# A change to a kernel

A Trainium2 kernel in raw Bass. Each change is traced through the code before it is run; then its result is given, and at the end why.

## The inputs

From the reference program:

~~~python
D_MODEL = 1024
BATCH = 1
SEQ = 1024
DEPTH = 1
HEAD_DIM = 64
N_HEADS = D_MODEL // HEAD_DIM
N_HEADS_SB = N_HEADS // 2
N_HEADS_DIL = N_HEADS - N_HEADS_SB
D_SB = N_HEADS_SB * HEAD_DIM
D_DIL = N_HEADS_DIL * HEAD_DIM
D_IN = 3 * D_SB + 3 * D_DIL
D_FF = 2816
DILATED_PATTERNS = ((128, 1), (512, 4), (2048, 16))
BLOCK = 128
ROPE_THETA = 10000.0
RMS_EPS = 1e-6
HALF_STEP = 0.5
kernel_name = 'hybrid_stickbreak_dilated_macaron'
_drawn_inputs = setup_inputs
def setup_inputs(seed: int = 0) -> dict:
    key = jax.random.key(seed)
    ks = jax.random.split(key, 16)
    def normal(k, shape, scale):
        return jax.random.normal(k, shape, jnp.float32) * scale
    def gain(k, shape):
        return 1.0 + 0.02 * jax.random.normal(k, shape, jnp.float32)
    dm, df = D_MODEL ** -0.5, D_FF ** -0.5
    return {
        'x': normal(ks[0], (BATCH, SEQ, D_MODEL), 1.0),
        'ffn1_norm': gain(ks[1], (DEPTH, D_MODEL)),
        'ffn1_w_gate': normal(ks[2], (DEPTH, D_MODEL, D_FF), dm),
        'ffn1_w_up': normal(ks[3], (DEPTH, D_MODEL, D_FF), dm),
        'ffn1_w_down': normal(ks[4], (DEPTH, D_FF, D_MODEL), df),
        'mix_norm': gain(ks[5], (DEPTH, D_MODEL)),
        'w_in': normal(ks[6], (DEPTH, D_MODEL, D_IN), dm),
        'sb_out_norm': gain(ks[7], (DEPTH, D_SB)),
        'dil_out_norm': gain(ks[8], (DEPTH, D_DIL)),
        'w_out': normal(ks[9], (DEPTH, D_MODEL, D_MODEL), dm),
        'ffn2_norm': gain(ks[10], (DEPTH, D_MODEL)),
        'ffn2_w_gate': normal(ks[11], (DEPTH, D_MODEL, D_FF), dm),
        'ffn2_w_up': normal(ks[12], (DEPTH, D_MODEL, D_FF), dm),
        'ffn2_w_down': normal(ks[13], (DEPTH, D_FF, D_MODEL), df),
        'final_norm': gain(ks[14], (D_MODEL,)),
    }
def setup_inputs(seed=0):
    import zlib
    import numpy as np
    out = dict(_drawn_inputs(seed))
    spreads = {}
    factors = {'ffn1_norm': 5.052,
     'sb_out_norm': 5.703,
     'dil_out_norm': 5.956,
     'ffn2_norm': 8.0,
     'final_norm': 2.873}
    for name, (base, spread) in spreads.items():
        noise = np.random.default_rng([zlib.crc32(name.encode()), seed]).standard_normal(out[name].shape)
        drawn = base * np.exp(spread * noise) if base else spread * noise
        out[name] = jnp.asarray(drawn.astype(out[name].dtype))
    for name, factor in factors.items():
        out[name] = (out[name] * factor).astype(out[name].dtype)
    return out
~~~

## The kernel

This version passes the check below. Parts that the changes do not touch are left out, as marked.

~~~python
from contextlib import ExitStack
import numpy as np
import concourse.bass as bass
from concourse import mybir
F32 = mybir.dt.float32
F32R = mybir.dt.float32r
ALU = mybir.AluOpType
ACT = mybir.ActivationFunctionType
P = 128
SEQ = 1024
D = 1024
DFF = 2816
HEAD = 64
HALF = 512
TT = SEQ // P
KT = D // P
CH = 2
PAIRS = 4
GROUP = D // 2
EPS = 1e-6
SCALE = HEAD ** -0.5
NEG = -1e30
class Norm:
    def __init__(self, sem, tag, b, gain, xn_hi, xn_lo):
        self.b, self.gain, self.xn_hi, self.xn_lo = b, gain, xn_hi, xn_lo
        self.square_root = sem(f"{tag}_sum_of_squares_and_root")
        self.rstd = sem(f"{tag}_rstd")
# ... lines 28 to 53 left out
    def turn(self, pe, r, bank, read=0):
        b, half, f = self.b, r // 2, 4 * (r % 2)
# ... lines 56 to 65 left out
        half, f = r // 2, 4 * (r % 2)
# ... lines 67 to 71 left out
        half, f = r // 2, 4 * (r % 2)
# ... lines 73 to 81 left out
NP = DFF // (2 * P)
# ... lines 83 to 86 left out
RING = 8
# ... lines 88 to 93 left out
DOWN = ((H11, "w00", 0, True, (0, 0)), (H21, "w10", 4, True, (0, 0)), (HS2, T2_AT, 0, False, (0, 1)),
# ... lines 95 to 99 left out
def ffn_block(nc, b, sem, tag, weights, norm, next_norm, t, scratch, x_src, store, load_x=False, next_weights=None,
              final_gain=None):
# ... lines 102 to 105 left out
        raw = (b.w_raw, t.up_raw)
# ... lines 107 to 142 left out
        w_sum, w_hi_done, w_split = sem(f"{tag}_w_sum"), sem(f"{tag}_w_hi_done"), sem(f"{tag}_w_split")
# ... lines 144 to 150 left out
        y_added = sem(f"{tag}_y_added")
        stored = sem(f"{tag}_stored")
# ... lines 153 to 156 left out
        block = ctx.enter_context(nc.Block())
# ... lines 158 to 629 left out
STEPS = 8
SB_KIND, DIL_KIND = 0, 1
HALVES = 6
Q, K, V = 0, 1, 2
PRODUCTS = ((Q, 0), (K, 0), (Q, 1), (K, 1), (V, 0), (V, 1))
ROTATED = 4
ROTATE_BEHIND = 1
UNITS = ((3, 2), (3, 2), (3, 3, 2), (3, 3, 2), (3, 3, 2, 0), (3, 3, 2, 0), (2, 2, 1, 0, 0), (0, 0, 1, 0, 0))
ENDS = {next(s for s in range(STEPS) if sum(map(sum, UNITS[:s + 1])) >= KT * (j + 1)): j for j in range(HALVES)}
# ... lines 639 to 644 left out
def bank_count(s):
    return sum(banks_of(u) for u in range(s))
BANKS = bank_count(STEPS)
# ... lines 648 to 665 left out
def v_turned_in(it, kind, s, project):
    if s == 0:
        return it, kind, 1
    if s == STEPS - 1 and project:
        return it + (kind + 1) // 2, (kind + 1) % 2, 0
    return None
# ... lines 672 to 697 stand in the diff
        w_loaded = [sem(f"w_loaded{i}") for i in range(2)]
        w_hi_done, w_split = sem("w_hi_done"), sem("w_split")
# ... lines 700 to 702 left out
        rot_cos, rot_sin, rot_sum = (sem(f"rot_{n}") for n in ("cos", "sin", "sum"))
        rot_hi_done, rot_split = sem("rot_hi_done"), sem("rot_split")
        z_ready = sem("z_ready")
        gates_ready, products_ready, sb_weights = sem("gates_ready"), sem("products_ready"), sem("sb_weights")
        dil_max, dil_negmax, dil_exp, dil_inv, dil_weights = (
# ... lines 708 to 718 stand in the diff
        values = b.ps[:, BANK_PV, :].rearrange("p (a n c) -> p a n c", a=2, n=2)
        def n_keys(s):
# ... lines 721 to 727 left out
        def pair_of(it, kind, ahead):
            k = kind + ahead
# ... lines 730 to 735 stand in the diff
                n = 3 * kind + piece
                slot = n % 2
                first = address(sp, (6 * it + n) * P)
# ... lines 739 to 747 stand in the diff
                    for part in range(2):
                        src = head * HEAD + part * 32
                        dst = head * HEAD + (1 - part) * 32
                        sp.dma_start(rot_swap[j % 2][dst:dst + 32, :], qk_raw[j % 2][src:src + 32, :]
                                     ).then_inc(rot_swapped[j % 2], 16)
            def store_part(it, kind, part):
                cols = slice(part * HALF, (part + 1) * HALF)
                sp.wait_ge(o_copied, 1 + STEPS * run(it, kind) + 4 * part + 4)
                for head in range(2):
                    first = address(sp, kind * GROUP + it * P + head * HEAD)
                    sp.dma_start(o_dram[bass.ds(first, HEAD), cols], o_stage[:, head, cols]
                                 ).then_inc(o_stored[part], 16)
            def one_run(it, kind, project=True, more=True):
                it1, kind1 = pair_of(it, kind, 1)
                it2, kind2 = pair_of(it, kind, 2)
                if project:
                    load_weights(it1, kind1, V)
                if kind1 == DIL_KIND:
                    swap_halves(it1, kind1, 0)
                    swap_halves(it1, kind1, 1)
                if more:
                    load_weights(it2, kind2, Q)
# ... lines 770 to 787 stand in the diff
            sp.sem_inc(w_loaded[1], 16)
            load_weights(0, 0, V)
            sp.wait_ge(b.x_stored, 16 * TT)
# ... lines 791 to 795 left out
            sp.sem_inc(o_stored[0], 32)
            sp.sem_inc(o_stored[1], 32)
            with sp.Fori(0, PAIRS - 1) as it:
# ... lines 799 to 807 stand in the diff
                for a in range(2):
                    nk = n_keys(s)
                    beta = weight[s % 2][a][:, SEQ - nk:SEQ]
                    pool.wait_ge(products_ready, 2 * STEPS * it + 2 * s + a + 1)
                    pool.tensor_tensor(beta, beta, stay[s % 2][a][:, SEQ - nk + 1:SEQ + 1], ALU.mult
                                       ).then_inc(sb_weights, 1)
            def split_weights(it, kind, piece):
                n = 3 * kind + piece
                slot = n % 2
# ... lines 817 to 819 left out
            def rotate_cos(it, j):
# ... lines 821 to 824 left out
                pool.tensor_tensor(rot_out[:, :], qk_raw[j % 2][:, :], cos_sb[:, half * HALF:(half + 1) * HALF],
                                   ALU.mult).then_inc(rot_cos, 1)
            def projected_lo(it, j):
                piece, half = PRODUCTS[j]
                cols = slice(half * HALF, (half + 1) * HALF)
# ... lines 830 to 866 stand in the diff
                if j == 2:
# ... lines 868 to 872 left out
            with pool.Fori(0, PAIRS - 1) as it:
# ... lines 874 to 880 stand in the diff
                n = 3 * kind + piece
                slot = n % 2
                act.wait_ge(w_loaded[slot], 16 * (3 * it + n // 2 + 1))
# ... lines 884 to 922 left out
            def projected(it, kind, j, bank=BANK_PROJ):
                piece, half = PRODUCTS[j]
                cols = slice(half * HALF, (half + 1) * HALF)
# ... lines 926 to 928 left out
                else:
                    if kind == DIL_KIND:
                        act.wait_ge(rot_split, 1 + ROTATED * it + j - (j > 0))
                    if kind == SB_KIND and (j > 1 or not (isinstance(it, int) and it == 0)):
                        act.wait_ge(sb_split, ROTATED * it + j - (j > 0))
                    act.activation(qk_raw[j % 2][:, :], b.ps[:, bank, :], ACT.Copy).then_inc(proj_free, 1)
                if piece != V and kind == SB_KIND:
                    act.wait_ge(proj_free, 1 + HALVES * run(it, kind) + j + 1)
                    act.activation(qk_hi[kind][piece][:, cols], qk_raw[j % 2][:, :], ACT.Copy).then_inc(sb_hi_done, 1)
# ... lines 938 to 946 stand in the diff
                act.activation(qk_hi[DIL_KIND][piece][:, half * HALF:(half + 1) * HALF], rot_out[:, :],
                               ACT.Copy).then_inc(rot_hi_done, 1)
            def values_low(it, kind, s):
                act.wait_ge(pv_ready, 4 + BANKS * run(it, kind) + bank_count(s + 1))
                act.activation(o_low[:, :, :], values[HEAD:P, :, 0, :], ACT.Copy
                               ).then_inc(o_low_done, 1)
            def step(it, kind, s, project=True, last=False):
                it1, kind1 = pair_of(it, kind, 1)
                nit, nkind, ns = (it, kind, s + 1) if s < STEPS - 1 else (it1, kind1, 0)
                ahead = not (last and s == STEPS - 1)
                leads = nkind == SB_KIND
                if ahead and leads:
                    elementwise(nit, nkind, ns, 0)
                if v_turned_in(it, kind, s, project):
                    i = turn_index(s, -1, True)
                    v_hi_part(*v_turned_in(it, kind, s, project), 1 + TURNS * run(it, kind) + i, BANK_TURN + i % 2)
                for j in range(banks_of(s)):
                    if project and ends_before(s, j):
                        projected(it1, kind1, ENDS[s])
                    weights_hi(it, kind, s, j, project)
                    if values_done(it, kind, s, j):
                        values_low(*values_done(it, kind, s, j))
                    if ahead and not leads and j == 0:
# ... lines 970 to 975 stand in the diff
                    projected(it1, kind1, ENDS[s])
                if project and s == 0:
                    split_weights(it1, kind1, K)
                if project and ENDS.get(s) == 2:
# ... lines 980 to 989 stand in the diff
            norm.hi_part(act, 2, 0)
            for j in range(HALVES):
# ... lines 992 to 1010 left out
        def _(dve):
# ... lines 1012 to 1086 left out
            def step(it, kind, s, project=True, last=False):
                it1, kind1 = pair_of(it, kind, 1)
                nit, nkind, ns = (it, kind, s + 1) if s < STEPS - 1 else (it1, kind1, 0)
                ahead = not (last and s == STEPS - 1)
                rot = None
                if project and kind1 == DIL_KIND and ENDS.get(s - 1, HALVES) < ROTATED:
                    rot = (it1, ENDS[s - 1])
                leads = nkind == DIL_KIND
                if ahead and leads:
                    elementwise(nit, nkind, ns, 0)
                if v_turned_in(it, kind, s, project):
                    i = turn_index(s, -1, True)
                    v_lo_part(*v_turned_in(it, kind, s, project), 1 + TURNS * run(it, kind) + i, BANK_TURN + i % 2)
                for j in range(banks_of(s)):
                    weights_lo(it, kind, s, j, project)
                    if values_done(it, kind, s, j):
                        values_out(*values_done(it, kind, s, j))
                    if ahead and not leads and j == 0:
                        elementwise(nit, nkind, ns, 0)
                    if ahead and j == (0 if leads else min(1, banks_of(s) - 1)):
# ... lines 1107 to 1119 stand in the diff
            norm.lo_part(dve, 2, 0)
            for j in range(HALVES):
                if j == 0:
# ... lines 1123 to 1128 stand in the diff
                for a in range(2):
                    ones = dve.memset(stay[s][a][:, SEQ:SEQ + 1], 1.0)
            ones.then_inc(tables_ready, 1)
# ... lines 1132 to 1141 left out
        def _(pe):
# ... lines 1143 to 1220 left out
            def values_behind(it, kind, s, j, n):
                bank = banks_back(it, kind, s, j, n)
                if bank:
                    it0, kind0, s0, _ = bank
                    weighted_values(*bank, not (isinstance(it0, int) and it0 == PAIRS - 1 and kind0 == DIL_KIND))
            def step(it, kind, s, proj=True, last=False):
                it1, kind1 = pair_of(it, kind, 1)
                nit, nkind, ns = (it, kind, s + 1) if s < STEPS - 1 else (it1, kind1, 0)
                if not (last and s == STEPS - 1):
                    scores(nit, nkind, ns)
                if v_turned_in(it, kind, s, proj):
                    i = turn_index(s, -1, True)
                    turn_v(*v_turned_in(it, kind, s, proj), BANK_TURN + i % 2, 1 + TURNS * run(it, kind) + i - 1)
# ... lines 1234 to 1246 stand in the diff
            pe.sem_inc(proj_free, 1)
            pe.sem_inc(proj_ready, 1)
            pe.sem_inc(pv_ready, 4)
            pe.sem_inc(o_copied, 1)
            pe.sem_inc(rot_split, 1)
# ... lines 1252 to 1270 left out
def stage_free(it, kind, s):
    v_turn = not (isinstance(it, int) and it == PAIRS - 1 and kind == DIL_KIND)
    if s < 2:
        n = turn_index(s + STEPS - 2, banks_of(s + STEPS - 2) - 1, True) + 1 - TURNS
    else:
        n = turn_index(s - 2, banks_of(s - 2) - 1, v_turn) + 1
# ... lines 1277 to 1436 stand in the diff
    def __init__(self, sb, work=None):
        self.work = sb("work", [P, TT * D]) if work is None else work
        self.xr_hi, self.xr_lo = (sb(f"x_operands_{n}", [P, 3, 4, HALF], F32R) for n in ("hi", "lo"))
        self.wr_hi, self.wr_lo = (sb(f"w_ring_{n}", [P, 4, HALF], F32R) for n in ("hi", "lo"))
# ... lines 1441 to 1443 left out
def constants():
    half = HEAD // 2
    inv_freq = np.float32(10000.0) ** (-np.arange(half, dtype=np.float32) / np.float32(half))
    ang = (np.arange(SEQ, dtype=np.float32)[None, :] * inv_freq[:, None]).astype(np.float32).astype(np.float64)
    cos, sin = np.cos(ang).astype(np.float32), np.sin(ang).astype(np.float32)
# ... lines 1449 to 1453 left out
    mask = np.stack([neg[row], neg[row + HEAD], ident[row], ident[row + HEAD]], axis=1)
# ... lines 1455 to 1458 left out
    log_count = np.where(count > 0, np.log(np.maximum(count, 1.0)) / SCALE, NEG).astype(np.float32)
    return {"ident_c": ident, "mask_c": mask, "log_count_c": log_count, "cos_c": cos_rows, "sin_c": sin_rows}
def build(nc, a, out):
    x_dram = nc.dram_tensor("x_between", [SEQ, D], F32, kind="Internal").ap()
    o_dram = nc.dram_tensor("o_between", [D, SEQ], F32, kind="Internal").ap()
    with ExitStack() as ctx:
        def sem(name):
            return ctx.enter_context(nc.semaphore(name))
        def sb(name, shape, dt=F32):
            return ctx.enter_context(nc.sbuf_tensor(name, shape, dt))
        b = Buffers()
        b.ps = ctx.enter_context(nc.psum_tensor("banks", [P, 8, HALF], F32))
        b.ident = sb("ident_sb", [P, P])
        gains = sb("gains_sb", [P, 4, KT])
        b.eps, b.sumsq, b.root, b.rstd = sb("eps", [P, 1]), sb("sumsq", [P, TT]), sb("root", [P, TT]), sb("rstd", [P, TT])
        b.scaled = sb("scaled_rows", [P, 4, D])
        b.w_raw = sb("w_raw", [P, CH, KT, P])
        b.w_hi = [sb(f"w_hi{t}", [P, KT, P], F32R) for t in range(CH)]
        b.w_lo = [sb(f"w_lo{t}", [P, KT, P], F32R) for t in range(CH)]
        b.first_pair = [sb(f"first_{n}", [P, KT, SEQ], F32R) for n in ("hi", "lo")]
# ... lines 1479 to 1482 left out
        mix_norm = Norm(sem, "mix_norm", b, gains[:, 1, :], *b.first_pair)
        ffn2_norm = Norm(sem, "ffn2_norm", b, gains[:, 3, :], None, None)
        final_norm = Norm(sem, "final_norm", b, None, None, None)
        scratch = (nc.dram_tensor("h_operands", [NP, P, 7, HALF], F32, kind="Internal").ap(),
                   nc.dram_tensor("down_operands", [NP, P, 2, 2, HALF], F32, kind="Internal").ap())
        with ExitStack() as first:
# ... lines 1489 to 1504 stand in the diff
    import concourse.bacc as bacc
    from concourse.bass_utils import run_bass_kernel_spmd as run
# ... lines 1507 to 1515 left out
        "mix_norm": feature_tiles(i["mix_norm"]),
# ... lines 1517 to 1533 left out
~~~

## The check

Each version is built for the chip and then run in the instruction-level simulator with its race detector on. The run must end, and the outputs must be finite and agree with the reference within bounds. A version can fail by a data race, a semaphore race, a deadlock, NaN or inf, wrong values, a read of memory that it has not written, or a refusal by the build. The simulator fills memory that was never written with NaN and refuses most reads of bytes that still belong to an earlier tile.

## Change 1, to the kernel above

~~~diff
--- before.py
+++ after.py
@@ -672,26 +672,51 @@
 def units_between(s, j):
     start = sum(map(sum, UNITS[:s])) + sum(UNITS[s][:j])
     return start, start + UNITS[s][j]
-def heads_block(nc, b, sem, norm, w_in, mask, log_count, cos, sin, o_dram, w_out, group_gain):
+OUT_TILES = 4
+OUT_SUMS = ((0, 1, 2), (3, 4), (5, 6), (7,))
+SUMS_IN_SLOT = {9: 0, 18: 1}
+SUMS_BEHIND = {15: 2, 19: 3}
+FIRST_SLOT = 10
+IN_SLOTS = BANKS - FIRST_SLOT
+TILE_IN_SLOT = {3: 0, 4: 1, 6: 2, 8: 3, 14: 4, 18: 5}
+PRODUCTS_OUT = 4 * TT
+def slot_of(s, j):
+    return bank_count(s) + j
+def heads_block(nc, outer, b, sem, norm, w_in, mask, log_count, cos, sin, o_dram, w_out, group_gain, x_dram):
     with ExitStack() as ctx:
         def sb(name, shape, dt=F32):
             return ctx.enter_context(nc.sbuf_tensor(f"heads_{name}", shape, dt))
-        cos_sb, sin_sb = sb("cos", [P, SEQ]), sb("sin", [P, SEQ])
+        with ExitStack() as early:
+            def until_last_run(name, shape, dt=F32):
+                return early.enter_context(nc.sbuf_tensor(f"heads_{name}", shape, dt))
+            stay = [[until_last_run(f"stay{s}{a}", [P, SEQ + 1]) for a in range(2)] for s in range(2)]
+            cos_sb, sin_sb = until_last_run("cos", [P, SEQ]), until_last_run("sin", [P, SEQ])
+            mask_f, mask_r = until_last_run("mask_f", [P, 4, P]), until_last_run("mask_r", [P, 4, P], F32R)
+            rot_swap = [until_last_run(f"rot_swap{i}", [P, HALF]) for i in range(2)]
+            qk_raw = [until_last_run(f"qk_raw{i}", [P, HALF]) for i in range(2)]
+            rot_out = until_last_run("rot_out", [P, HALF])
+            v_turned = until_last_run("v_feature_major", [P, HALF])
+            sb_hi = [until_last_run(f"{n}_hi0", [P, SEQ], F32R) for n in "qk"]
+            sb_lo = [until_last_run(f"{n}_lo0", [P, SEQ], F32R) for n in "qk"]
+            sb_v = until_last_run("v_both0", [P, TT, 2, P], F32R)
+        b.x_second = outer.enter_context(nc.sbuf_tensor("x_second", [P, TT * D], F32))
+        b.x = b.x_second[:, :].rearrange("p (t d) -> p t d", d=D)
+        o_raw, o_sq = [sb(f"o_raw{i}", [P, KT, P]) for i in range(2)], sb("o_sq", [P, 2, KT // 2, P])
+        o_hi = [sb(f"o_hi{i}", [P, KT, P], F32R) for i in range(2)] + b.w_hi
+        o_lo = [sb(f"o_lo{i}", [P, KT, P], F32R) for i in range(2)] + b.w_lo
+        o_fold = sb("o_fold", [P, OUT_TILES, 2, P])
+        sb("pad", [P, 8])
+        unit = sb("ones", [P, 1])
+        root, rstd = sb("root", [P, 2 * TT]), sb("rstd", [P, 2 * TT])
         log_count_sb = sb("log_count", [P, SEQ])
-        mask_f = sb("mask_f", [P, 4, P])
         wt = sb("wt", [P, 4, 4, 2, P], F32R)
         o_stage = sb("o_stage", [HEAD, 2, SEQ])
         w_raw, w_hi, w_lo = [b.w_raw[:, i, :, :] for i in range(2)], b.w_hi, b.w_lo
-        qk_hi = [[sb(f"{n}_hi{kind}", [P, SEQ], F32R) for n in "qk"] for kind in range(2)]
-        qk_lo = [[sb(f"{n}_lo{kind}", [P, SEQ], F32R) for n in "qk"] for kind in range(2)]
-        v_both = [sb(f"v_both{kind}", [P, TT, 2, P], F32R) for kind in range(2)]
+        qk_hi = [sb_hi, [sb(f"{n}_hi1", [P, SEQ], F32R) for n in "qk"]]
+        qk_lo = [sb_lo, [sb(f"{n}_lo1", [P, SEQ], F32R) for n in "qk"]]
+        v_both = [sb_v, sb("v_both1", [P, TT, 2, P], F32R)]
         o_low = sb("o_low", [HEAD, 2, P])
-        v_turned = sb("v_feature_major", [P, HALF])
         weight = [[b.scaled[:, 2 * s + a, :] for a in range(2)] for s in range(2)]
-        stay = [[sb(f"stay{s}{a}", [P, SEQ + 1]) for a in range(2)] for s in range(2)]
-        qk_raw = [sb(f"qk_raw{i}", [P, HALF]) for i in range(2)]
-        rot_swap, rot_out = [sb(f"rot_swap{i}", [P, HALF]) for i in range(2)], sb("rot_out", [P, HALF])
-        mask_r = sb("mask_r", [P, 4, P], F32R)
         row_max, neg_max, row_sum, row_inv = (sb(n, [P, 4]) for n in ("row_max", "neg_max", "row_sum", "row_inv"))
         tables_loaded = sem("tables_loaded")
         tables_ready = sem("tables_ready")
@@ -708,11 +733,17 @@
             sem(f"dil_{n}") for n in ("max", "negmax", "exp", "inv", "weights"))
         scores_seen = sem("dil_scores_seen")
         turned, turn_hi_done, turn_split = sem("turned"), sem("turn_hi_done"), sem("turn_split")
-        out_w_loaded = [sem(f"out_w_loaded{i}") for i in range(2)]
+        out_w_loaded = [sem(f"out_w_loaded{i}") for i in range(KT // 2)]
         out_w_hi_done, out_w_gained, out_w_split = (sem(f"out_w_{n}") for n in ("hi_done", "gained", "split"))
         pv_ready, o_low_done, o_low_sum, o_copied = (
             sem("pv_ready"), sem("o_low_done"), sem("o_low_sum"), sem("o_copied"))
         o_stored = [sem(f"o_stored{h}") for h in range(2)]
+        o_loaded = [sem(f"out_o_loaded{i}") for i in range(2)]
+        x_loaded = [sem(f"out_x_loaded{t}") for t in range(TT // 2)]
+        o_hi_done, o_split, o_squared = sem("out_o_hi_done"), sem("out_o_split"), sem("out_o_squared")
+        o_halved, o_folded, x_stored = sem("out_o_halved"), sem("out_o_folded"), sem("out_x_stored")
+        ones_set, sums_ready, root_done, rstd_done = (sem(f"out_{n}") for n in ("ones", "sums", "root", "rstd"))
+        y_ready, y_added = sem("out_y_ready"), sem("out_y_added")
         block = ctx.enter_context(nc.Block())
         BANK_PV, BANK_TURN, BANK_PROJ = 4, 5, 7
         z_banks = [b.ps[:, 2 * a:2 * a + 2, :].rearrange("p a c -> p (a c)") for a in range(2)]
@@ -730,6 +761,16 @@
             return it + k // 2, k % 2
         def run(it, kind):
             return 2 * it + kind
+        BANK_OUT, BANK_SUM = 7, 3
+        def out_bank(m):
+            return BANK_OUT if m < IN_SLOTS else m % 3
+        def sums_bank(i):
+            return BANK_OUT if i == 0 else BANK_SUM
+        def sums_columns(i):
+            first = 2 * OUT_SUMS[i][0]
+            return slice(first, first + 2 * len(OUT_SUMS[i]))
+        def out_w_raw(f):
+            return (b.w_raw[:, f, :, :].rearrange("p k c -> p (k c)") if f < 2 else b.x[:, f, :])
         @block.sync
         def _(sp):
             def load_weights(it, kind, piece):
@@ -739,9 +780,30 @@
                 sp.wait_ge(w_split, 2 + 6 * it + n - 1)
                 sp.dma_start(w_raw[slot][:, :, :], w_in[bass.ds(first, P), :].rearrange(
                     "p (k c) -> p k c", k=KT)).then_inc(w_loaded[slot], 16)
-            def load_out_weights(f):
-                sp.dma_start(b.w_raw[:, f % 2, :, :], w_out[f * P:(f + 1) * P, :].rearrange(
-                    "p (k c) -> p k c", k=KT)).then_inc(out_w_loaded[f % 2], 16)
+            def load_out_weights(i):
+                to = b.w_raw[:, :, :, :].rearrange("p t k c -> p t (k c)") if i == 0 else b.x[:, 2 * i:2 * i + 2, :]
+                sp.dma_start(to, w_out[2 * i * P:2 * (i + 1) * P, :].rearrange("(t p) d -> p t d", p=P)
+                             ).then_inc(out_w_loaded[i], 16)
+            def load_x(pair):
+                sp.dma_start(b.x[:, 2 * pair:2 * pair + 2, :], x_dram[2 * pair * P:2 * (pair + 1) * P, :].rearrange(
+                    "(t p) d -> p t d", p=P)).then_inc(x_loaded[pair], 16)
+            def load_o(t):
+                if t >= 2:
+                    sp.wait_ge(o_split, t - 1)
+                    sp.wait_ge(o_squared, t - 1)
+                sp.dma_start(o_raw[t % 2][:, 0:KT - 1, :], o_dram[0:D - P, t * P:(t + 1) * P].rearrange(
+                    "(f p) c -> p f c", p=P)).then_inc(o_loaded[t % 2], 16)
+            def last_features(t):
+                if t >= 2:
+                    sp.wait_ge(o_split, t - 1)
+                    sp.wait_ge(o_squared, t - 1)
+                sp.wait_ge(o_copied, 1 + STEPS * run(PAIRS - 1, DIL_KIND) + t + 1)
+                for head in range(2):
+                    sp.dma_start(o_raw[t % 2][head * HEAD:(head + 1) * HEAD, KT - 1, :],
+                                 o_stage[:, head, t * P:(t + 1) * P]).then_inc(o_loaded[t % 2], 16)
+            def store_x(t):
+                sp.wait_ge(y_added, 4 * t + 4)
+                sp.dma_start(x_dram[t * P:(t + 1) * P, :], b.x[:, t, :]).then_inc(x_stored, 16)
             def swap_halves(it, kind, j):
                 sp.wait_ge(proj_free, 1 + HALVES * run(it, kind) + j + 1)
                 for head in range(2):
@@ -770,18 +832,44 @@
                 if kind1 == DIL_KIND:
                     swap_halves(it1, kind1, 2)
                     swap_halves(it1, kind1, 3)
-                if not project:
-                    for f in range(2, KT):
-                        sp.wait_ge(out_w_split, f - 1)
-                        load_out_weights(f)
                 store_part(it, kind, 0)
                 if more:
                     load_weights(it2, kind2, K)
-                elif project:
-                    sp.wait_ge(w_split, 2 + 6 * PAIRS)
-                    load_out_weights(0)
-                    load_out_weights(1)
-                store_part(it, kind, 1)
+                    store_part(it, kind, 1)
+            def last_run():
+                sp.wait_ge(w_split, 2 + 6 * PAIRS)
+                load_out_weights(0)
+                sp.wait_ge(sb_weights, 2 * STEPS * PAIRS)
+                sp.wait_ge(rot_split, 1 + ROTATED * PAIRS)
+                for i in range(1, KT // 2):
+                    load_out_weights(i)
+                load_x(0)
+                store_part(PAIRS - 1, SB_KIND, 1)
+                sp.wait_ge(pv_ready, 4 + BANKS * run(PAIRS - 1, DIL_KIND))
+                for part in range(2):
+                    sp.wait_ge(o_stored[part], 32 * 2 * PAIRS)
+                load_o(0)
+                load_o(1)
+                last_features(0)
+                last_features(1)
+                for t in range(2, 4):
+                    load_o(t)
+                    last_features(t)
+                load_o(4)
+                sp.wait_ge(out_w_split, KT)
+                for pair in range(1, TT // 2):
+                    load_x(pair)
+                load_o(5)
+                last_features(4)
+                last_features(5)
+                store_x(0)
+                load_o(6)
+                last_features(6)
+                store_x(1)
+                load_o(7)
+                last_features(7)
+                for t in range(2, TT):
+                    store_x(t)
             sp.sem_inc(w_split, 4)
             sp.sem_inc(w_hi_done, 2)
             sp.sem_inc(w_loaded[0], 16)
@@ -799,9 +887,8 @@
                 one_run(it, SB_KIND)
                 one_run(it, DIL_KIND)
             one_run(PAIRS - 1, SB_KIND, more=False)
-            one_run(PAIRS - 1, DIL_KIND, project=False, more=False)
-            for h in range(2):
-                sp.wait_ge(o_stored[h], 32 * (2 * PAIRS + 1))
+            last_run()
+            b.x_stored = x_stored
         @block.gpsimd
         def _(pool):
             def products(it, s):
@@ -830,37 +917,56 @@
                 pool.wait_ge(sb_hi_done, ROTATED * it + j + 1)
                 pool.tensor_tensor(qk_lo[SB_KIND][piece][:, cols], qk_raw[j % 2][:, :],
                                    qk_hi[SB_KIND][piece][:, cols].bitcast(F32), ALU.subtract).then_inc(sb_split, 1)
-            def step(it, kind, s, project=True, last=False):
+            def step(it, kind, s):
                 it1, kind1 = pair_of(it, kind, 1)
                 if s < STEPS - 1:
                     if kind == SB_KIND:
                         products(it, s + 1)
-                elif not last and kind1 == SB_KIND:
+                elif kind1 == SB_KIND:
                     products(it1, 0)
-                if project and ENDS.get(s, HALVES) < ROTATED:
+                if ENDS.get(s, HALVES) < ROTATED:
                     if kind1 == DIL_KIND:
                         rotate_cos(it1, ENDS[s])
                     else:
                         projected_lo(it1, ENDS[s])
-                if project and s == 0:
+                if s == 0:
                     split_weights(it1, kind1, K)
-                if project and ENDS.get(s) == 2:
+                if ENDS.get(s) == 2:
                     split_weights(it1, kind1, V)
-                if more_after(it, project) and ENDS.get(s) == 3:
+                if more_after(it, True) and ENDS.get(s) == 3:
                     split_weights(*pair_of(it, kind, 2), Q)
             def split_out_weights(f):
-                raw = b.w_raw[:, f % 2, :, :].rearrange("p k c -> p (k c)")
+                raw = out_w_raw(f)
                 pool.wait_ge(out_w_hi_done, f + 1)
                 pool.tensor_tensor(raw, raw, group_gain[:, f:f + 1].to_broadcast([P, D]), ALU.mult
                                    ).then_inc(out_w_gained, 1)
-                pool.wait_ge(out_w_gained, f + 1)
+                pool.wait_ge(out_w_gained, f // 2 + 1)
                 pool.tensor_tensor(norm.xn_lo[:, f, :], raw, norm.xn_hi[:, f, :].bitcast(F32), ALU.subtract
                                    ).then_inc(out_w_split, 1)
-            def one_run(it, kind, project=True, last=False):
+            def result_tile(t):
+                pool.wait_ge(o_hi_done, t + 1)
+                pool.tensor_tensor(o_lo[t % OUT_TILES][:, :, :], o_raw[t % 2][:, :, :],
+                                   o_hi[t % OUT_TILES][:, :, :].bitcast(F32), ALU.subtract).then_inc(o_split, 1)
+                pool.wait_ge(o_squared, t + 1)
+                pool.tensor_tensor(o_sq[:, :, 0:2, :], o_sq[:, :, 0:2, :], o_sq[:, :, 2:4, :], ALU.add
+                                   ).then_inc(o_halved, 1)
+                pool.wait_ge(o_halved, t + 1)
+                if t >= OUT_TILES:
+                    pool.wait_ge(sums_ready, 1 if t < 7 else 2)
+                pool.tensor_tensor(o_fold[:, t % OUT_TILES, :, :], o_sq[:, :, 0, :], o_sq[:, :, 1, :], ALU.add
+                                   ).then_inc(o_folded, 1)
+            def one_run(it, kind):
                 for s in range(STEPS):
-                    step(it, kind, s, project, last)
-                    if last:
-                        split_out_weights(s)
+                    step(it, kind, s)
+            def last_run():
+                split_out_weights(0)
+                split_out_weights(2)
+                result_tile(0)
+                split_out_weights(4)
+                result_tile(1)
+                split_out_weights(6)
+                for t in range(2, TT):
+                    result_tile(t)
             for j in range(HALVES):
                 if j < ROTATED:
                     projected_lo(0, j)
@@ -874,7 +980,7 @@
                 one_run(it, SB_KIND)
                 one_run(it, DIL_KIND)
             one_run(PAIRS - 1, SB_KIND)
-            one_run(PAIRS - 1, DIL_KIND, project=False, last=True)
+            last_run()
         @block.scalar
         def _(act):
             def split_weights(it, kind, piece):
@@ -938,9 +1044,23 @@
             def split_out_weights(f):
                 if f == 0:
                     act.wait_ge(proj_ready, 1 + HALVES * 2 * PAIRS)
-                act.wait_ge(out_w_loaded[f % 2], 16 * (f // 2 + 1))
-                act.activation(norm.xn_hi[:, f, :], b.w_raw[:, f % 2, :, :].rearrange("p k c -> p (k c)"), ACT.Copy,
-                               scale=group_gain[:, f:f + 1]).then_inc(out_w_hi_done, 1)
+                act.wait_ge(out_w_loaded[f // 2], 16)
+                act.activation(norm.xn_hi[:, f, :], out_w_raw(f), ACT.Copy, scale=group_gain[:, f:f + 1]
+                               ).then_inc(out_w_hi_done, 1)
+            def result_tile(t):
+                act.wait_ge(o_loaded[t % 2], 48 * (t // 2 + 1))
+                if t >= OUT_TILES:
+                    act.wait_ge(y_ready, 4 * (t - OUT_TILES + 1))
+                act.activation(o_hi[t % OUT_TILES][:, :, :], o_raw[t % 2][:, :, :], ACT.Copy).then_inc(o_hi_done, 1)
+                if t > 0:
+                    act.wait_ge(o_folded, t)
+                act.activation(o_sq[:, :, :, :].rearrange("p g f c -> p (g f) c"), o_raw[t % 2][:, :, :], ACT.Square
+                               ).then_inc(o_squared, 1)
+            def roots(i):
+                cols = sums_columns(i)
+                act.wait_ge(sums_ready, i + 1)
+                act.activation(root[:, cols], b.ps[:, sums_bank(i), 0:cols.stop - cols.start], ACT.Sqrt,
+                               scale=1.0 / GROUP, bias=b.eps[:, 0:1]).then_inc(root_done, 1)
             def rotated_hi(it, j):
                 piece, half = PRODUCTS[j]
                 act.wait_ge(rot_sum, ROTATED * it + j + 1)
@@ -970,6 +1090,10 @@
                         elementwise(nit, nkind, ns, 0)
                     if ahead and j == (0 if leads else min(1, banks_of(s) - 1)):
                         elementwise(nit, nkind, ns, 1)
+                    if last and slot_of(s, j) in TILE_IN_SLOT:
+                        result_tile(TILE_IN_SLOT[slot_of(s, j)])
+                    if last and slot_of(s, j) in SUMS_IN_SLOT:
+                        roots(SUMS_IN_SLOT[slot_of(s, j)])
                 if project and kind1 == DIL_KIND and ENDS.get(s - 1, HALVES) < ROTATED:
                     rotated_hi(it1, ENDS[s - 1])
                 if project and ends_before(s, banks_of(s)):
@@ -980,10 +1104,15 @@
                     split_weights(it1, kind1, V)
                 if more_after(it, project) and ENDS.get(s) == 3:
                     split_weights(*pair_of(it, kind, 2), Q)
-                if last:
-                    split_out_weights(s)
+                if last and 2 * s < KT:
+                    split_out_weights(2 * s)
+                    split_out_weights(2 * s + 1)
                 if last and s == STEPS - 1:
                     values_low(it, kind, s)
+                    result_tile(6)
+                    result_tile(7)
+                    for i in sorted(SUMS_BEHIND.values()):
+                        roots(i)
             def one_run(it, kind, first=0, end=STEPS, project=True, last=False):
                 for s in range(first, end):
                     step(it, kind, s, project, last)
@@ -1107,13 +1236,50 @@
                         elementwise(nit, nkind, ns, 1)
                     if j == min(ROTATE_BEHIND, banks_of(s) - 1) and rot:
                         rotate(*rot)
+                    if last:
+                        behind_slot(slot_of(s, j))
                 if ahead and nkind == DIL_KIND:
                     normalize(nit, ns, 0)
                     normalize(nit, ns, 1)
                 if rot:
                     rotated_lo(*rot)
+                if last and 0 < s <= KT // 2:
+                    split_out_weights(2 * s - 1)
                 if last and s == STEPS - 1:
+                    for m in range(IN_SLOTS, IN_SLOTS + 2):
+                        add_product(m)
                     values_out(it, kind, s)
+                    for m in range(IN_SLOTS + 2, PRODUCTS_OUT):
+                        for i in SUMS_BEHIND.values():
+                            if m == 4 * OUT_SUMS[i][0]:
+                                reciprocals(i)
+                        add_product(m)
+            def split_out_weights(f):
+                dve.wait_ge(out_w_hi_done, f + 1)
+                dve.scalar_tensor_tensor(out=norm.xn_lo[:, f, :], in0=out_w_raw(f), scalar=group_gain[:, f:f + 1],
+                                         in1=norm.xn_hi[:, f, :].bitcast(F32), op0=ALU.mult, op1=ALU.subtract
+                                         ).then_inc(out_w_split, 1)
+            def reciprocals(i):
+                cols = sums_columns(i)
+                dve.wait_ge(root_done, i + 1)
+                dve.reciprocal(rstd[:, cols], root[:, cols]).then_inc(rstd_done, 1)
+                dve.wait_ge(rstd_done, i + 1)
+            def add_product(m):
+                t, half, group = m // 4, m % 4 // 2, m % 2
+                at = b.x[:, t, half * HALF:(half + 1) * HALF]
+                if m % 8 == 0:
+                    dve.wait_ge(x_loaded[t // 2], 16)
+                dve.wait_ge(y_ready, m + 1)
+                if group == 1:
+                    dve.wait_ge(y_added, m)
+                dve.scalar_tensor_tensor(out=at, in0=b.ps[:, out_bank(m), :],
+                                         scalar=rstd[:, 2 * t + group:2 * t + group + 1], in1=at,
+                                         op0=ALU.mult, op1=ALU.add).then_inc(y_added, 1)
+            def behind_slot(slot):
+                if slot in SUMS_IN_SLOT:
+                    reciprocals(SUMS_IN_SLOT[slot])
+                if slot >= FIRST_SLOT:
+                    add_product(slot - FIRST_SLOT)
             def one_run(it, kind, first=0, end=STEPS, project=True, last=False):
                 for s in range(first, end):
                     step(it, kind, s, project, last)
@@ -1123,6 +1289,7 @@
                     norm.lo_part(dve, 3, 0)
                 if j == 4:
                     v_lo_part(0, 0, 0, 0, BANK_TURN + 1)
+            dve.memset(unit[:, :], 1.0).then_inc(ones_set, 1)
             dve.wait_ge(tables_loaded, 16 * 4)
             dve.tensor_copy(mask_r[:, :, :], mask_f[:, :, :])
             for s in range(2):
@@ -1234,13 +1401,61 @@
                 for j in range(banks_of(s)):
                     if proj:
                         project(it1, kind1, *units_between(s, j))
+                    if last:
+                        in_slot(slot_of(s, j))
                     turn_weights(it, kind, s, j, proj)
                     values_behind(it, kind, s, j, 2)
                 if proj:
                     project(it1, kind1, *units_between(s, banks_of(s)))
                 if last and s == STEPS - 1:
+                    out_product(IN_SLOTS)
                     values_behind(it, kind, s, banks_of(s) - 1, 1)
+                    out_product(IN_SLOTS + 1)
                     values_behind(it, kind, s, banks_of(s) - 1, 0)
+                    for m in range(IN_SLOTS + 2, PRODUCTS_OUT):
+                        out_product(m)
+                        if m in SUMS_BEHIND:
+                            sums(SUMS_BEHIND[m])
+            def sums(i):
+                if i == 0:
+                    pe.wait_ge(ones_set, 1)
+                if i == 1:
+                    pe.wait_ge(dil_max, 2 * STEPS * PAIRS)
+                if i > 1:
+                    pe.wait_ge(root_done, i)
+                pe.wait_ge(o_folded, OUT_SUMS[i][-1] + 1)
+                for n, t in enumerate(OUT_SUMS[i]):
+                    for group in range(2):
+                        c = 2 * n + group
+                        last = pe.matmul(b.ps[:, sums_bank(i), c:c + 1], o_fold[:, t % OUT_TILES, group, :], unit[:, :],
+                                         start=(c == 0), stop=True, skip_group_check=True)
+                last.then_inc(sums_ready, 1)
+            def out_product(m):
+                t, half, group = m // 4, m % 4 // 2, m % 2
+                cols = slice(half * HALF, (half + 1) * HALF)
+                hi, lo = o_hi[t % OUT_TILES], o_lo[t % OUT_TILES]
+                out = b.ps[:, out_bank(m), :]
+                if m == 0:
+                    pe.wait_ge(out_w_split, KT)
+                    pe.wait_ge(root_done, 1)
+                elif m < IN_SLOTS:
+                    pe.wait_ge(y_added, m)
+                if m == IN_SLOTS:
+                    pe.wait_ge(dil_max, 2 * STEPS * PAIRS)
+                if m >= IN_SLOTS + 3:
+                    pe.wait_ge(y_added, m - 2)
+                pe.wait_ge(o_split, t + 1)
+                for i in range(KT // 2):
+                    f = group * (KT // 2) + i
+                    pe.matmul(out, hi[:, f, :], norm.xn_hi[:, f, cols], start=(i == 0), stop=False)
+                    pe.matmul(out, hi[:, f, :], norm.xn_lo[:, f, cols], start=False, stop=False)
+                    last = pe.matmul(out, lo[:, f, :], norm.xn_hi[:, f, cols], start=False, stop=(i == KT // 2 - 1))
+                last.then_inc(y_ready, 1)
+            def in_slot(slot):
+                if slot in SUMS_IN_SLOT:
+                    sums(SUMS_IN_SLOT[slot])
+                if slot >= FIRST_SLOT:
+                    out_product(slot - FIRST_SLOT)
             def one_run(it, kind, first=0, end=STEPS, proj=True, last=False):
                 for s in range(first, end):
                     step(it, kind, s, proj, last)
@@ -1277,160 +1492,6 @@
     return 1 + TURNS * (2 * it + kind) + n
 def more_after(it, project):
     return project and not (isinstance(it, int) and it == PAIRS - 1)
-OQ = 256
-def output_block(nc, b, sem, w_split_buffers, o_split_buffers, o_dram, x_dram):
-    with ExitStack() as ctx:
-        def sb(name, shape, dt=F32):
-            return ctx.enter_context(nc.sbuf_tensor(f"out_{name}", shape, dt))
-        (w_hi, w_lo), (o_hi, o_lo) = w_split_buffers, o_split_buffers
-        o_raw = [b.scaled[:, i, :].rearrange("p (f c) -> p f c", c=OQ) for i in range(4)]
-        o_sq = sb("o_sq", [P, KT, OQ])
-        ones = sb("ones", [P, 1])
-        root, rstd = sb("root", [P, 2 * TT]), sb("rstd", [P, 2 * TT])
-        o_loaded = [sem(f"out_o_loaded{i}") for i in range(4)]
-        x_loaded = [sem(f"out_x_loaded{t}") for t in range(TT // 2)]
-        o_hi_done, o_split, o_squared = sem("out_o_hi_done"), sem("out_o_split"), sem("out_o_squared")
-        o_halved, o_folded, stored = sem("out_o_halved"), sem("out_o_folded"), sem("out_x_stored")
-        ones_set, sums_ready, root_done, rstd_done = (sem(f"out_{n}") for n in ("ones", "sums", "root", "rstd"))
-        y_ready, y_added = sem("out_y_ready"), sem("out_y_added")
-        block = ctx.enter_context(nc.Block())
-        QUARTERS = SEQ // OQ
-        BANK_SUM = (7, 4, 5, 6)
-        SUMS_BEHIND = {1: 0, 3: 1, 9: 2, 15: 3}
-        def features(group):
-            return slice(group * (KT // 2), (group + 1) * (KT // 2))
-        COLS = 2 * OQ // P
-        @block.sync
-        def _(sp):
-            def load_o(q):
-                for group in range(2):
-                    n = 2 * q + group
-                    if n >= 4:
-                        sp.wait_ge(o_split, n - 3)
-                        sp.wait_ge(o_squared, n - 3)
-                    sp.dma_start(o_raw[n % 4], o_dram[group * GROUP:(group + 1) * GROUP, q * OQ:(q + 1) * OQ]
-                                 .rearrange("(f p) c -> p f c", p=P)).then_inc(o_loaded[n % 4], 16)
-            def load_x(pair):
-                sp.dma_start(b.x[:, 2 * pair:2 * pair + 2, :], x_dram[2 * pair * P:2 * (pair + 1) * P, :].rearrange(
-                    "(t p) d -> p t d", p=P)).then_inc(x_loaded[pair], 16)
-            load_o(0)
-            load_x(0)
-            load_o(1)
-            load_x(1)
-            load_o(2)
-            load_o(3)
-            load_x(2)
-            load_x(3)
-            for t in range(TT):
-                sp.wait_ge(y_added, 4 * t + 4)
-                sp.dma_start(x_dram[t * P:(t + 1) * P, :], b.x[:, t, :]).then_inc(stored, 16)
-            b.x_stored = stored
-        @block.gpsimd
-        def _(pool):
-            for n in range(2 * QUARTERS):
-                first = n % 2 * (KT // 2)
-                pool.wait_ge(o_squared, n + 1)
-                pool.tensor_tensor(o_sq[:, first:first + 2, :], o_sq[:, first:first + 2, :],
-                                   o_sq[:, first + 2:first + 4, :], ALU.add).then_inc(o_halved, 1)
-                pool.wait_ge(o_halved, n + 1)
-                pool.tensor_tensor(o_sq[:, first, :], o_sq[:, first, :], o_sq[:, first + 1, :], ALU.add
-                                   ).then_inc(o_folded, 1)
-        @block.scalar
-        def _(act):
-            def quarter(q):
-                for group in range(2):
-                    n = 2 * q + group
-                    act.wait_ge(o_loaded[n % 4], 16 * (q // 2 + 1))
-                    act.activation(o_hi[:, features(group), q * OQ:(q + 1) * OQ], o_raw[n % 4], ACT.Copy
-                                   ).then_inc(o_hi_done, 1)
-                for group in range(2):
-                    n = 2 * q + group
-                    if q > 0:
-                        act.wait_ge(sums_ready, q)
-                    act.activation(o_sq[:, features(group), :], o_raw[n % 4], ACT.Square).then_inc(o_squared, 1)
-            def roots(q):
-                act.wait_ge(sums_ready, q + 1)
-                act.activation(root[:, q * COLS:(q + 1) * COLS], b.ps[:, BANK_SUM[q], 0:COLS], ACT.Sqrt,
-                               scale=1.0 / GROUP, bias=b.eps[:, 0:1]).then_inc(root_done, 1)
-            quarter(0)
-            roots(0)
-            quarter(1)
-            for t in range(TT):
-                if t in (1, 3):
-                    roots(t // 2 + 1)
-                    quarter(t // 2 + 2)
-                if t == 4:
-                    roots(3)
-        @block.vector
-        def _(dve):
-            def quarter(q):
-                tok = slice(q * OQ, (q + 1) * OQ)
-                for group in range(2):
-                    n = 2 * q + group
-                    dve.wait_ge(o_hi_done, n + 1)
-                    dve.tensor_tensor(o_lo[:, features(group), tok], o_raw[n % 4],
-                                      o_hi[:, features(group), tok].bitcast(F32), ALU.subtract
-                                      ).then_inc(o_split, 1)
-            def reciprocals(q):
-                cols = slice(q * COLS, (q + 1) * COLS)
-                dve.wait_ge(root_done, q + 1)
-                dve.reciprocal(rstd[:, cols], root[:, cols]).then_inc(rstd_done, 1)
-            dve.memset(ones[:, :], 1.0).then_inc(ones_set, 1)
-            quarter(0)
-            reciprocals(0)
-            quarter(1)
-            for t in range(TT):
-                if t in (1, 3):
-                    reciprocals(t // 2 + 1)
-                    quarter(t // 2 + 2)
-                    dve.wait_ge(o_squared, 2 * (t // 2 + 3))
-                if t == 5:
-                    reciprocals(3)
-                dve.wait_ge(x_loaded[t // 2], 16)
-                if t % 2 == 0:
-                    dve.wait_ge(rstd_done, t // 2 + 1)
-                for half in range(2):
-                    cols = slice(half * HALF, (half + 1) * HALF)
-                    for group in range(2):
-                        m = 4 * t + 2 * half + group
-                        dve.wait_ge(y_ready, m + 1)
-                        if group == 1:
-                            dve.wait_ge(y_added, m)
-                        dve.scalar_tensor_tensor(out=b.x[:, t, cols], in0=b.ps[:, m % 3, :],
-                                                 scalar=rstd[:, 2 * t + group:2 * t + group + 1],
-                                                 in1=b.x[:, t, cols], op0=ALU.mult, op1=ALU.add
-                                                 ).then_inc(y_added, 1)
-        @block.tensor
-        def _(pe):
-            def sums(q):
-                pe.wait_ge(o_folded, 2 * q + 2)
-                for tt in range(OQ // P):
-                    for group in range(2):
-                        c = 2 * tt + group
-                        last = pe.matmul(b.ps[:, BANK_SUM[q], c:c + 1],
-                                         o_sq[:, group * (KT // 2), tt * P:(tt + 1) * P], ones[:, :],
-                                         start=(c == 0), stop=True, skip_group_check=True)
-                last.then_inc(sums_ready, 1)
-            pe.wait_ge(ones_set, 1)
-            for t in range(TT):
-                tok = slice(t * P, (t + 1) * P)
-                for half in range(2):
-                    cols = slice(half * HALF, (half + 1) * HALF)
-                    for group in range(2):
-                        m = 4 * t + 2 * half + group
-                        out = b.ps[:, m % 3, :]
-                        pe.wait_ge(o_split, 2 * (t // 2) + group + 1)
-                        if m >= 3:
-                            pe.wait_ge(y_added, m - 2)
-                        for i in range(KT // 2):
-                            f = group * (KT // 2) + i
-                            pe.matmul(out, o_hi[:, f, tok], w_hi[:, f, cols], start=(i == 0), stop=False)
-                            pe.matmul(out, o_hi[:, f, tok], w_lo[:, f, cols], start=False, stop=False)
-                            last = pe.matmul(out, o_lo[:, f, tok], w_hi[:, f, cols], start=False,
-                                             stop=(i == KT // 2 - 1))
-                        last.then_inc(y_ready, 1)
-                        if m in SUMS_BEHIND:
-                            sums(SUMS_BEHIND[m])
 class Buffers:
     pass
 class FfnTiles:
@@ -1489,16 +1550,12 @@
             t = FfnTiles(lambda name, shape, dt=F32: first.enter_context(nc.sbuf_tensor(f"ffn1_{name}", shape, dt)))
             ffn_block(nc, b, sem, "ffn1", (a["ffn1_w_gate"], a["ffn1_w_up"], a["ffn1_w_down"]), ffn1_norm, mix_norm,
                       t, scratch, a["x"], x_dram, load_x=True, next_weights=a["w_in"])
-        heads_block(nc, b, sem, mix_norm, a["w_in"], a["mask_c"], a["log_count_c"], a["cos_c"], a["sin_c"], o_dram,
-                    a["w_out"], gains[:, 2, :])
-        with nc.sbuf_tensor("x_second", [P, TT * D], F32) as work:
-            b.x = work[:, :].rearrange("p (t d) -> p t d", d=D)
-            with (nc.sbuf_tensor("out_o_hi", [P, KT, SEQ], F32R) as o_hi,
-                  nc.sbuf_tensor("out_o_lo", [P, KT, SEQ], F32R) as o_lo):
-                output_block(nc, b, sem, b.first_pair, (o_hi, o_lo), o_dram, x_dram)
+        with ExitStack() as outer:
+            heads_block(nc, outer, b, sem, mix_norm, a["w_in"], a["mask_c"], a["log_count_c"], a["cos_c"], a["sin_c"],
+                        o_dram, a["w_out"], gains[:, 2, :], x_dram)
             with ExitStack() as second:
                 t = FfnTiles(lambda name, shape, dt=F32: second.enter_context(
-                    nc.sbuf_tensor(f"ffn2_{name}", shape, dt)), work)
+                    nc.sbuf_tensor(f"ffn2_{name}", shape, dt)), b.x_second)
                 ffn_block(nc, b, sem, "ffn2", (a["ffn2_w_gate"], a["ffn2_w_up"], a["ffn2_w_down"]), ffn2_norm,
                           final_norm, t, scratch, x_dram, out, final_gain=a["final_norm"])
 def kernel(**inputs):
~~~

### Trace

1. Hunks in order.
- Constants `OUT_SUMS`, `SUMS_IN_SLOT`, `SUMS_BEHIND`, `FIRST_SLOT`, `TILE_IN_SLOT`. `heads_block` gains an `early` stack closed at once, then `x_second`, `o_raw`, `o_sq`, `o_hi`, `o_lo`, `o_fold`, `pad`, `ones`, `root`, `rstd` over the same bytes.
- Semaphores of the old output block move in; `out_w_loaded` becomes 4, `o_loaded` 2. Helpers choose banks 7, 3 and m%3.
- Sync: new weight, x, o and last-feature loads; new `last_run`.
- Pool: even weight splits, `result_tile`.
- Scalar: `result_tile`, `roots`, two weight tiles per step.
- Vector: odd splits, reciprocals, `add_product`.
- Tensor: `sums`, `out_product` in slots.
- `output_block` goes; `build` adds `outer`.

2. Layout, assuming tensors follow one another. Early bytes per partition: stay 4×4100=16400, cos and sin to 24592, masks to 28688, rot_swap to 32784, qk_raw to 36880, rot_out to 38928, v_turned to 40976, sb_hi to 49168, sb_lo to 57360, sb_v to 65552. New: x 0–32768, o_raw to 40960, o_sq to 45056, o_hi to 53248, o_lo to 61440, o_fold to 65536, pad to 65568, then `ones`. Does `ones`, set at the start, overlap sb_v? 65568 exceeds 65552, so `sb("pad", [P, 8])` keeps it clear. Allocator rounding is not printed.

3. Space. Heads: 65568 + 132 (ones, root, rstd) + log_count 4096 + wt 16384 + o_stage 8192 + qk 16384 + v 8192 + o_low 1024 + 64 = 120036. Printed shared buffers: 512+128+100+16384+3×8192+65536 = 107236. The sum is 227272 against 229376 (224 KiB); the Trainium skill's SBUF page reserves 16 KiB for descriptor scratch, but the passing version, only about 150 bytes smaller, already exceeds that. The growth is tiny.

4. Are early buffers dead when overwritten? x gets weights at 8192 and up, and `load_x(0)` at 0–8192, behind `sb_weights >= 64` (2·8·4, every stay product) and `rot_split >= 17` (initial 1 plus 16). That covers stay, cos, sin, rot_swap and qk_raw. Whether the last dilated scores use the mask is in left-out lines; nothing printed shows it.

5. v_turned is still read in the last run: `v_turned_in` gives part 1 at s=0. Does `load_o(1)` hit it early? Sync first waits `pv_ready >= 4 + 20*7 = 144`. UNITS imply banks 1,1,2,2,3,3,4,4, so BANKS=20. The last bank of run 6 is issued two slots behind, in slot 1 of run 7, after `turn_v` in step 0. The tensor page says matmuls start and complete in program order, so v_turned, sb_hi, sb_lo and sb_v are all finished.

6. o_stored: initial 32 plus 7 runs of 32 = 256 = `32 * 2 * PAIRS`. The eighth run is no longer stored; `last_features` takes its 128 features from o_stage, and `load_o` reads rows 0–895. Rows 896–1023 are kind 1, it 3: they match. `one_run` skips part 1 when `more` is false, but `last_run` calls `store_part(PAIRS - 1, SB_KIND, 1)`.

7. o_loaded: 16 + 2×16 = 48 a tile, waited as `48 * (t // 2 + 1)`. Tile 2 starts only after `o_split >= 1` and `o_squared >= 1`, both behind the full 48. No increments of two tiles mix, and the raw readers have finished.

8. Weights. Scalar does 0,1 after step 0, up to 6,7 after step 3. Pool does 0,2,4,6 and waits `out_w_gained >= f // 2 + 1`: 1,2,3,4, its own counts. Vector does 1,3,5,7 after steps 1–4, reading ungained raw and multiplying itself; Pool touches only even tiles. out_w_split ends at 8, and all its waits ask for 8. Overwriting xn follows `proj_ready >= 49`. `load_x(1..3)` follows split 8, so raw tiles 2–7 are dead. w_split reaches 26, the value the older code waited for too.

9. Can the engines wait in a circle? Scalar order: splits 0–3, tile 0 (slot 3), splits 4,5, tile 1, splits 6,7, tile 2 (slot 6). Pool order: 0, 2, tile 0, 4, tile 1, 6, tile 2: compatible. Tile t needs o_copied of step t; last slots are 0,1,3,5,8,11,15,19, and tiles 0–3 come three slots later, tiles 4 and 5 later still. Values lag two slots, so it is available. Vector's split 5 after step 3 needs Scalar past tile 0, which needs only Vector's slot 2 or 3.

10. Slot 9: PE `sums(0)` needs o_folded 3 (tile 2, slot 6); Scalar roots and Vector reciprocals follow. Slot 10: m=0 waits split 8 and root_done 1. Slot 11: m=1 waits y_added 1, given by Vector in slot 10. Middle, slot 14: tile 4 needs y_ready 4, from slot 13. Slot 18: `sums(1)` needs o_folded 5; tile 5 needs y_ready 8, from slot 17; then roots(1), reciprocals(1). Each edge points backwards.

11. Tail. m=10 and 11 each precede one of the last two value products; Vector adds both before `values_out`. Tile 6 needs y_ready 12, which m=11 supplies; tile 7 needs 16, from m=15, before `sums(2)`. load_o(7) needs o_split 6 and `store_x(1)` y_added 8; last_features(7) needs o_copied 65, from values_out. PE m=19 needs y_added 17, but Vector blocks first at m=20 for root_done 3. Sums(3), after m=19, needs only root_done 3 and o_folded 8. No circle appears.

12. PSUM. Bank 7 held projections; its last V copy feeds `turn_v`, ahead of slot 9 on PE. m=0 waits the root read, and m<10 waits the previous add. At m=10 banks 1,2,0 belonged to scores; `dil_max >= 64` closes Vector's reads. Whether Scalar reads those scores later is in left-out lines. m≥13 waits y_added m-2, so m-3 has left its bank. Sums 2 and 3 in bank 3 wait the earlier root, and sums 1 waits `dil_max >= 64`; start at c=0 clears the bank's bits and later columns overwrite, as the PSUM page describes.

13. Rings. o_hi[t%4] waits y_ready 4(t-3); Pool's o_lo follows that through o_hi_done. o_fold: tiles 4–6 replace tiles 0–2, used by sums 0; tile 7 replaces tile 3, used by sums 1 (`1 if t < 7 else 2`). o_sq waits o_folded t. o_hi[2:] are w_hi, dead since proj_ready 49.

14. Operands: Pool sees SBUF only, DMA SBUF and DRAM only; Vector takes one PSUM tensor plus x. Column pairs 2t+group match OUT_SUMS; rstd of tile 5 is ready at m=20, of tile 7 at m=28. x_second outlives `ctx` because it is entered on `outer`, allocated below the others, and FFN2 receives that same tensor, with x_stored at 128 as before.

15. Nothing printed fails. The riskiest access is `load_o(1)` over v_turned, closed by `sp.wait_ge(pv_ready, 4 + BANKS * run(PAIRS - 1, DIL_KIND))`. The remaining doubt is unseen: score reads after dil_max, mask use, and allocator rounding. The forecast is a pass.

Verdict before the run: it passes the check (chance of passing: 77 in 100).

### Result

The version read memory that it had not written, or went out of bounds.

~~~text
RuntimeError: Attempt to read data for sbuf tensor heads_ones (id: 57) accessed memory that's potentially conflicting with
  - heads_v_both0 (line 691, 
~~~

## Why change 1 failed

Another version passed the same check. Against the failing version:

~~~diff
--- before.py
+++ after.py
@@ -705,7 +705,7 @@
         o_hi = [sb(f"o_hi{i}", [P, KT, P], F32R) for i in range(2)] + b.w_hi
         o_lo = [sb(f"o_lo{i}", [P, KT, P], F32R) for i in range(2)] + b.w_lo
         o_fold = sb("o_fold", [P, OUT_TILES, 2, P])
-        sb("pad", [P, 8])
+        sb("pad", [P, 64])
         unit = sb("ones", [P, 1])
         root, rstd = sb("root", [P, 2 * TT]), sb("rstd", [P, 2 * TT])
         log_count_sb = sb("log_count", [P, SEQ])
~~~

The message names `heads_ones` against `heads_v_both0`. The early tensors come first, then their bytes are reused. Unrounded, `sb_v` ends at 65552, and `ones` stands after `o_fold` (65536) and `sb("pad", [P, 8])` (32 bytes), at 65568.

Each of the four `stay` tensors is 1025×4 = 4100 bytes. The refusal shows that the allocator rounds. With 32-byte rounding (likely; 16 or 64 also collide) each takes 4128, the early region ends at 65664, and `ones` begins 96 bytes inside `sb_v`.

`dve.memset(unit[:, :], 1.0)` runs in the prologue. Values for further pairs, and part 1 at `s == 0`, are turned into `sb_v` afterwards. In slot 9 of the last run `sums(0)` reads `unit` as the moving operand.

The rule comes from the check and the message: most reads of bytes that still belong to another, earlier tensor are refused, this matmul's read of `unit` among them. Overlap alone is not, since `x_second` reuses the bytes of `stay` in the version that passed. The pad of 64 floats puts `ones` at 65792, past 65664, which cures the overlap. In the failing version `root` overlapped `sb_v` too (with 32-byte rounding), but it is first written after `sb_v` is dead.

A chip would likely be harmed (not run): the code places both tensors on the same addresses, so the sums of squares would be taken with V values instead of ones. The lines that fill `sb_v` are left out.

The trace in hindsight. Step 2 went wrong: "65568 exceeds 65552, so `sb("pad", [P, 8])` keeps it clear." It assumed tensors packed to the byte, noted "Allocator rounding is not printed", and closed on a margin of 16 bytes. Four tensors of 4100 bytes, none a multiple of 16 or 32, were in view in `[P, SEQ + 1]`. Rounding each to 32 adds 112 bytes, seven times the margin, and an otherwise unused tensor named `pad` signalled that the author was fitting exactly this boundary. The one new tensor written in the prologue, while all the early ones are still in use, was `unit`, so this was the place to test. Step 15 listed rounding as a remaining doubt but ranked `load_o(1)` as riskier.

Step 4 is loose about layout: it names `qk_raw` in the passage on x, but `qk_raw` begins above 32768 even unrounded, under `o_raw`. Its conclusion stands, since sync passes the same `rot_split` wait before `load_o`. The slot counts and the sum of 227272 unrounded bytes recount correctly.

To carry over. When a change reuses freed SBUF and a tensor written early must lie past the freed region, recompute both ends with each tensor's size rounded up; a margin of a few bytes beside odd sizes such as `SEQ + 1` closes nothing.
